# A change to a kernel

A Trainium2 kernel in raw Bass. Each change is traced through the code before it is run; then its result is given, and at the end why.

## The inputs

From the reference program:

~~~python
D_MODEL = 2048
BATCH = 1
SEQ = 256
DEPTH = 1
CHUNK = 64
MLSTM_HEADS = 8
MLSTM_WIDTH = D_MODEL
MLSTM_HEAD_DIM = MLSTM_WIDTH // MLSTM_HEADS
QK_CONV_WIDTH = 4
POOL_GROUPS = 4
POOL_WIDTH = D_MODEL // 2
POOL_GROUP_DIM = POOL_WIDTH // POOL_GROUPS
POOL_WINDOWS = (2, 4, 8, 16)
RMS_EPS = 1e-6
IN_SPLITS = (MLSTM_WIDTH, MLSTM_WIDTH, MLSTM_WIDTH, MLSTM_WIDTH, MLSTM_WIDTH,
             MLSTM_HEADS, MLSTM_HEADS, POOL_WIDTH, POOL_WIDTH, D_MODEL, D_MODEL)
IN_WIDTH = 5 * MLSTM_WIDTH + 2 * MLSTM_HEADS + 2 * POOL_WIDTH + 2 * D_MODEL
N_META = 16
D_MIX = D_MODEL
Q_BLOCK = 128
ROPE_THETA = 10000.0
A_HEADS = 8
A_QK_DIM = 64
A_V_DIM = 2 * A_QK_DIM
A_WIDTH = A_HEADS * A_V_DIM
B_HEADS = 8
B_Q_LORA = 512
B_KV_LORA = 256
B_NOPE = 128
B_ROPE = 64
B_V_DIM = 128
B_WIDTH = B_HEADS * B_V_DIM
A_Q_COLS = A_HEADS * 2 * A_QK_DIM
A_K_COLS = A_HEADS * 2 * A_QK_DIM
A_V_COLS = A_WIDTH
A_G_COLS = A_WIDTH
B_CQ_COLS = B_Q_LORA
B_CKV_COLS = B_KV_LORA
def setup_inputs(seed=0):
    out = dict(first_inputs(seed))
    for name, value in second_inputs(seed + 1).items():
        if name != "x":
            out[name + "_2"] = value
    return out
def setup_inputs(seed=0):
    import zlib
    import numpy as np
    out = dict(_drawn_inputs(seed))
    spreads = {}
    factors = {'mlstm_i_bias': 64.0,
     'qk_conv_b': 8.0,
     'mlstm_norm_w': 2.725,
     'attn_norm_w_2': 6.274,
     'diff_lambda_2': 2.871,
     'diff_subln_w_2': 32.357,
     'mla_q_norm_w_2': 8.0,
     'mla_kv_norm_w_2': 8.0,
     'final_norm_w_2': 8.195}
    for name, (base, spread) in spreads.items():
        noise = np.random.default_rng([zlib.crc32(name.encode()), seed]).standard_normal(out[name].shape)
        drawn = base * np.exp(spread * noise) if base else spread * noise
        out[name] = jnp.asarray(drawn.astype(out[name].dtype))
    for name, factor in factors.items():
        out[name] = (out[name] * factor).astype(out[name].dtype)
    return out
~~~

## The kernel

This version passes the check below. Parts that the changes do not touch are left out, as marked.

~~~python
import math
import numpy as np
import concourse.bass as bass
from concourse import mybir
F32 = mybir.dt.float32
F32R = mybir.dt.float32r
ACT = mybir.ActivationFunctionType
ALU = mybir.AluOpType
AX = mybir.AxisListType
P = 128
D = 2048
S = 256
# ... lines 13 to 15 left out
TOK = S // P
# ... lines 17 to 22 left out
COLS = 512
SLOT_KC = 2
SLOT = SLOT_KC * COLS
RING = 4
LEAD = 3
GROUP = KC // SLOT_KC
# ... lines 29 to 53 left out
FIRST, SLOTS = first_slots()
# ... lines 55 to 64 left out
    out, last = [], []
# ... lines 66 to 70 left out
        last = of
    return out
LAYOUTS = slot_layouts()
OUT_ORDER = (0, 2, 1, 3)
# ... lines 75 to 88 left out
SMALL, SMALL_W = packed((
# ... lines 90 to 94 left out
CONST, CONST_W = packed((
    ("ones", 128), ("dmask", S), ("inv", 64), ("rel", KEYS),
    ("slope", 8), ("cos", L2), ("sin", L2), ("rot", 128)))
def build_program(nc, ctx, x, meta, w_stream, w_gates, pool_w, small_in, const_in, post_w, final_w, out):
# ... lines 99 to 101 left out
    R_X, R_C, R_Y, R_Z, R_V, R_T = 51200, 86016, 118784, 152064, 168704, 185088
# ... lines 103 to 105 left out
    raw = [sb(f"raw{r}", [P, SLOT_KC, COLS], F32, r * KB4) for r in range(RING)]
    wh_at = [sb(f"wh{r}", [P, SLOT_W], F32R, RING * KB4 + r * 4 * SLOT_W) for r in range(RING)]
    wl_at = [sb(f"wl{r}", [P, SLOT_W], F32R, RING * KB4 + (RING + r) * 4 * SLOT_W) for r in range(RING)]
    def slot_view(slot, layout):
        first, pitch = layout
        return slot[:, first:first + SLOT_KC * pitch].rearrange("p (c n) -> p c n", n=pitch)[:, :, 0:COLS]
    xh = sb("xh", [P, KC * S + RAMP[KC]], F32R, R_X)
    xl = sb("xl", [P, KC * S + RAMP[KC]], F32R, R_X + 16640)
    def ramped(t):
        return lambda kc: t[:, kc * S + RAMP[kc]:(kc + 1) * S + RAMP[kc]]
    def headed(head, t):
        return lambda kc: head[:, kc, :] if kc < AT_HEAD else ramped(t)(kc)
# ... lines 118 to 121 left out
    def plain(t):
        return lambda kc: t[:, kc, :]
# ... lines 124 to 131 left out
    xn = sb("xn", [P, TOK, D], F32, R_Y)
    xsq = sb("xsq", [P, TOK, D], F32, R_C)
# ... lines 134 to 159 left out
    cqn = sb("cqn", [P, TOK, COLS], F32, R_T)
    sqs = sb("sqs", [P, COLS], F32, R_T + 4352)
    sqk = sb("sqk", [P, 2, L2], F32, R_T + 4352)
    diagk = sb("diagk", [P, L2], F32, R_T + 2 * 4352)
    stat = sb("stat", [P, 144], F32, T4)
    x2h = sb("x2h", [P, KC, L2], F32R, R_X)
    x2l = sb("x2l", [P, KC, L2], F32R, R_X + 17408)
    metan = sb("metan", [META, D], F32, R_V)
    metasq = sb("metasq", [META, D], F32, R_T)
# ... lines 169 to 176 left out
    qhalf = [qst[0], small[:, slice(*SMALL["lambda"])]]
# ... lines 178 to 198 left out
    yn = sb("yn", [P, TOK, D], F32, R_C)
    finalw = sb("finalw", [P, D], F32, R_C + 16384)
    yw = sb("yw", [P, COLS], F32, R_X)
    x1r = sb("x1r", [P, TOK, D], F32, R_Y)
    ps = nc.alloc_psum_tensor("ps", [P, 8, 512], F32)
    def sm(name, a=0, n=None):
        lo, hi = SMALL[name]
        return small[:, lo + a:lo + a + (n or hi - lo - a)]
    def cn(name, a=0, n=None, p=P):
        lo, hi = CONST[name]
        return const[0:p, lo + a:lo + a + (n or hi - lo - a)]
# ... lines 210 to 218 left out
    on = sb("on", [P, TOK, D], F32, R_Z)
    postw = sb("postw", [P, D], F32, R_T + 2 * 4352)
    xr = sb("xr", [P, TOK, D], F32, R_Y)
# ... lines 222 to 226 left out
    raw_in = [sem(f"raw_in{r}") for r in range(RING)]
# ... lines 228 to 230 left out
    s_tile = sem("first_tile_summed")
    psum_free = [sem("psum_free0"), sem("psum_free1")]
    def wait(eng, s, v):
        if not isinstance(v, int) or v > 0:
            eng.wait_ge(s, v)
    def group_numbers():
        at, outp = 0, {}
        for name, kinds, times in STAGES:
            outp[name] = at
            at += times * len(kinds)
# ... lines 241 to 252 stand in the diff
                if before:
                    before(k)
                if isinstance(n, int) and n + k == 0:
                    pe.wait_ge(s_first_low, 1)
                else:
                    wait(pe, split_done, n + k + 1)
            r = (ring + k) % RING
            layout = LAYOUTS[(n if like is None else like) + k]
            whr, wlr = slot_view(wh_at[r], layout), slot_view(wl_at[r], layout)
            def free(c, at):
                if k == 0 and c == 0:
                    for s, v, o in frees:
                        if o == at:
                            wait(pe, s, v)
            two = tokens and tokens.stop - tokens.start <= S
            js = range(1 if tiles else cols // P)
            by_columns = half and k in (0, kcs // SLOT_KC - 1)
            for c, j in [(c, j) for j in js for c in range(SLOT_KC)] if by_columns else [
                    (c, j) for c in range(SLOT_KC) for j in js]:
                kc = k * SLOT_KC + c
                if isinstance(n, int) and n + k == 0 and (c, j) == (1, 0):
                    pe.wait_ge(split_done, 1)
                a, z = kc == 0, kc == kcs - 1
                kc = chunk(kc)
                if tiles:
# ... lines 278 to 286 stand in the diff
                    free(c, j)
                    pe.matmul(out_at(j), whr[:, c, f], hi(kc)[:, tokens], start=st, stop=False,
                              skip_group_check=True)
                    pe.matmul(out_at(j), whr[:, c, f], lo(kc)[:, tokens], start=False, stop=False,
                              skip_group_check=True)
                    last = pe.matmul(out_at(j), wlr[:, c, f], hi(kc)[:, tokens], start=False, stop=z,
# ... lines 293 to 299 stand in the diff
    def turned_chunk(c):
        bank = (4, 6, 2, 4)[c // 4] + c % 4 // 2
        return ps[:, bank, (c % 2) * S:(c % 2) * S + S]
    def half_bank(parity):
        return lambda j: ps[:, 2 * parity + j // 2, (j % 2) * S:(j % 2) * S + S]
    def whole_bank(first, width=COLS):
        return lambda m: ps[:, first + m, 0:width]
    def banks(parity):
        return ps[:, 2 * parity:2 * parity + 2, :].rearrange("p b (j s) -> p (b j) s", j=2)
    def turned_out(t):
        bank = TURNED_BANK[t]
# ... lines 311 to 349 left out
    pair = {name: sem("pair_" + name) for name in (
        "queries", "scores_d", "scores_m", "max_d", "exp_d", "mix", "max_m", "exp_m", "turned_d", "kept_d",
        "sums_d", "squares", "mean", "rstd", "scale", "normed_d", "turned_m", "kept_m",
# ... lines 353 to 355 left out
    s_out_gated, s_out_high, s_out_low, s_final_w_in, s_x1_back, s_y_summed, s_y_squares, s_y_mean, s_y_rstd, s_y_scaled = (
        sem("out_gated"), sem("out_high"), sem("out_low"), sem("final_w_in"), sem("x1_back"), sem("y_summed"),
        sem("y_squares"), sem("y_mean"), sem("y_rstd"), sem("y_scaled"))
# ... lines 359 to 363 left out
    def _(sp):
        sp.dma_start(small[:, 0:SMALL_FIRST], small_in[:, 0:SMALL_FIRST]).then_inc(s_small, 16)
        for n in range(RING):
            q = slice(n * COLS, (n + 1) * COLS)
# ... lines 368 to 373 left out
        with sp.Fori(1, SLOTS // RING) as i:
            for r in range(RING):
                sp.wait_ge(split_done, i * RING + (r - RING + 1))
                sp.dma_start(raw[r][:, :, :], w_stream[bass.ds(i * RING + r, 1), :, :, :].rearrange(
                    "o p c n -> p (o c) n")).then_inc(raw_in[r], 16)
        for n in range(SLOTS - SLOTS % RING, SLOTS):
            sp.wait_ge(split_done, n - RING + 1)
            sp.dma_start(raw[n % RING][:, :, :], w_stream[n]).then_inc(raw_in[n % RING], 16)
        for c in range(6):
            m, q = c // 3, slice((1 + c % 3) * COLS, (2 + c % 3) * COLS)
            sp.wait_ge(s_y_scaled, c + 1)
            sp.dma_start(out[m * P:(m + 1) * P, q], yn[:, m, q]).then_inc(s_out, 16)
# ... lines 386 to 388 left out
    def _(pe):
# ... lines 390 to 397 left out
        def warm(n, bank=0):
            for _ in range(n):
# ... lines 400 to 411 left out
        def groups(name, i, moving, token_kinds=(), before=None, before_tile=None):
            kinds = dict((a, b) for a, b, _ in STAGES)[name]
# ... lines 414 to 417 left out
            for j, kind in enumerate(kinds):
                by_token = kind in token_kinds
                pe_group(pe, FIRST[name] + i * per + off,
                         [(psum_free[j % 2], FIRST_G[name] // 2 + i * (len(kinds) // 2) + j // 2, 0)],
                         whole_bank(2 * (j % 2)) if by_token else half_bank(j % 2), moving[kind],
                         [slice(m * P, (m + 1) * P) for m in range(TOK)] if by_token else None, slice(0, S),
                         kcs=slots_of(kind) * SLOT_KC, like=FIRST[name] + one * per + off,
                         first_tile_early=name == "WO" and not in_loop and (i, j) == (1, 1),
                         before_tile=before_tile if name == "WO" and not in_loop and (i, j) == (1, 1) else None, before=before and (lambda k, j=j, kind=kind: before(j, kind, k)))
# ... lines 427 to 444 left out
        for kc in range(KC):
# ... lines 446 to 475 left out
        def turn_of(h):
# ... lines 477 to 526 left out
        def merging(i):
            groups("MG", i, {"ga": X if isinstance(i, int) else XM, "pa": Y, "gb": XM, "pb": Z},
                   before=lambda j, kind, k: projected(i, kind, k))
# ... lines 530 to 543 left out
        for i in range(2):
            groups("WO", i, {"wo": (plain(mh), plain(ml))}, token_kinds=("wo",),
                   before=lambda j, kind, k: merged_there(i, j, k), before_tile=x2_ahead)
# ... lines 547 to 580 left out
        pe_group(pe, n, [(psum_free[0], uses[0], 0)], whole_bank(0), X2, xtok, None, before=x2_there,
                 tile_order=[(k, [m]) for m in range(TOK) for k in range(2)] + [(k, range(TOK)) for k in range(2, GROUP)],
                 before_tile=x2_tile)
# ... lines 584 to 616 left out
        for stage in ("AK", "AV"):
            for j in range(2):
                pe_group(pe, FIRST[stage] + j * GROUP, both(), whole_bank(0, L2), X2, None, slice(0, L2), half=s_keys_half,
                         before=lambda k: second(stage, j, k))
                used(0, 1)
        for j in range(2):
            pe_group(pe, FIRST["AQ"] + j * GROUP, [(psum_free[j], uses[j], 0)], half_bank(j), X2, None,
                     slice(META, L2), before=lambda k: second("AQ", j, k))
            used(j)
        n = FIRST["UQ"]
        for j in range(3):
            pe_group(pe, n, [(psum_free[j], uses[j], 0)] if j < 2 else [(s_avn, 2, 0)], half_bank(j),
                     (plain(cqh), plain(cql)), None, slice(0, S), kcs=4, ring=n % RING)
# ... lines 630 to 632 left out
        n = FIRST["UKV"]
        for j in range(2):
            pe_group(pe, n, [(s_uk_kept, 1, 2)] if j else both(), lambda f: ps[:, UK_BANKS[j][f], 0:L2],
                     (plain(ckh), plain(ckl)), None, slice(0, L2), kcs=2, ring=n % RING)
# ... lines 637 to 644 left out
        for j in range(2):
            pe_group(pe, n, [(s_uk_kept, 3, 1)] if j else [(s_uk_kept, 2, 0), (s_rotation_used, 1, 2)],
                     whole_bank(UV_BANK[j]), (plain(ckh), plain(ckl)),
                     [slice(t * P, (t + 1) * P) for t in range(3)], None, kcs=2, ring=n % RING)
            n += 1
        def scores(p, odd):
            pe.wait_ge(pair["queries"], p * 4 + 4)
            for c in range(2):
                for t, (lo, w) in enumerate(((0, K0), (K0, L2))):
                    last = pe.matmul(ps[:, 2 + c, lo:lo + w], qhalf[c][:, t * P:(t + 1) * P],
                                     ak[:, bass.ds(p, 1), 0:w].rearrange("p o s -> p (o s)"), start=True, stop=True)
            last.then_inc(pair["scores_d"], 1)
            for t, (lo, w) in enumerate(((0, K0), (K0, L2))):
                pe.matmul(ps[:, 4, lo:lo + w], qst[1][:, t * P:(t + 1) * P],
                          kn[:, bass.ds(p, 1), 0:w].rearrange("p o s -> p (o s)"), start=True, stop=False)
                last = pe.matmul(ps[:, 4, lo:lo + w], qrot[odd][:, t * P:(t + 1) * P], kpe[:, 0:w],
                                 start=False, stop=True)
            last.then_inc(pair["scores_m"], 1)
        def turned(w, s):
            for at, lo in ((0, 0), (P, K0), (2 * P, K0 + P)):
                turn(ps[:, 5, at:at + P], w[:, lo:lo + P])
            for at, lo in ((0, P), (P, K0 + 2 * P)):
                last = turn(ps[0:META, 6, at:at + P], w[:, lo:lo + META])
# ... lines 668 to 675 left out
        def turn_gated(t):
# ... lines 677 to 685 left out
            for c in range(4):
                for m in range(TOK):
                    last = turn(turned_out(t)[:, c, m * P:(m + 1) * P],
                                gates[:, 4 * OUT_ORDER[t] + c, m * P:(m + 1) * P])
# ... lines 690 to 721 left out
        def gate_group(q):
            pe_group(pe, FIRST["G"] + q * GROUP, [(s_gsum, q, 0)] if not isinstance(q, int) or q else [],
                     whole_bank(0), X2, xtok, None, ring=FIRST["G"] % RING, like=FIRST["G"] + GROUP,
                     before=lambda k: attention(q, k))
# ... lines 726 to 728 left out
        with pe.Fori(1, 3) as q:
            gate_group(q)
        gate_group(3)
        for j in range(4):
            def out_there(k):
                if j == 0:
                    if k < 2:
                        quarter(H, k, 0)
                    if ("w2", k) in TURNED_AT:
                        turn_gated(TURNED_AT.index(("w2", k)))
# ... lines 739 to 745 stand in the diff
            if name in breaks:
                breaks[name]()
                prev = None
            end = FIRST[STAGES[at + 1][0]] if at + 1 < len(STAGES) and STAGES[at + 1][0] in breaks else SLOTS
            per = sum(map(slots_of, kinds))
            n0 = FIRST[name]
            def body(i, prev):
                off = 0
                for j, kind in enumerate(kinds):
                    here = n0 + i * per + off
                    for k in range(slots_of(kind)):
# ... lines 757 to 762 left out
                        if not isinstance(i, int) or here + k + LEAD < end:
                            like = n0 + (i if isinstance(i, int) else 1) * per + off + k + LEAD
                            split(here + k + LEAD, (n0 + off + k + LEAD) % RING, LAYOUTS[like])
# ... lines 766 to 784 left out
    def _(act):
        def drain():
            act.drain()
        def split(n, r, layout):
            act.wait_ge(raw_in[r], 16 * slot_turn(n, r) + 16)
            wait(act, slots_done, n - RING + 1)
            act.activation(slot_view(wh_at[r], layout), raw[r][:, :, :], ACT.Copy).then_inc(wh_done, 1)
        act.sem_inc(s_head_kept, 1)
        act.dma_start(xn[:, 1, 0:COLS], x[P:2 * P, 0:COLS]).then_inc(s_x[0], 16)
        def x_squares(m, h):
            q = slice(h * 1024, h * 1024 + 1024)
            act.wait_ge(s_x[2 * h + 1], 2 * 16)
            act.activation(xsq[:, m, q], xn[:, m, q], ACT.Square, scale=D ** -0.5,
                           accum_out=stat[:, 4 + 2 * m + h:5 + 2 * m + h])
            act.drain().then_inc(s_x_squares, 1)
        def high_parts(hi, b, name, s, halves=(0, 1)):
            for p in (2 * b + half for half in halves):
                for c in (2 * p, 2 * p + 1):
                    last = act.activation(hi(c), turned_chunk(c), ACT.Copy,
                                          scale=sm(name, c, 1))
                last.then_inc(s, 1)
        def x_high_parts(b, halves=(0, 1)):
            act.wait_ge(s_x_turned, b + 1)
            high_parts(ramped(xh), b, "norm_pre", s_x_high, halves)
# ... lines 809 to 818 left out
        def out_squares(q, m):
            act.activation(work[1][:, 0:2, :].rearrange("p a s -> p (a s)"), ps[:, 2 * (q % 2) + m, :], ACT.Square,
                           accum_out=stat[:, 12 + 4 * m + q:13 + 4 * m + q])
            act.drain()
        def y_squares(q, m):
            act.wait_ge(s_y_summed, 2 * q + m + 1)
            act.activation(sqs[:, :], yn[:, m, q * COLS:(q + 1) * COLS], ACT.Square, scale=D ** -0.5,
                           accum_out=stat[:, 12 + 4 * m + q:13 + 4 * m + q])
            act.drain().then_inc(s_y_squares, 1)
        def evac(kind, k, i, j, done):
            if kind == "qk":
                q = i * 2 + j
                if k == 1:
# ... lines 832 to 835 left out
                    for jj in range(4):
                        last = act.activation(
                            work[0][:, jj, :], work[1][:, jj, :], ACT.Identity,
                            bias=small[:, bass.ds(SMALL["conv_b"][0] + q * 4 + jj, 1)],
                            scale=small[:, bass.ds(SMALL["conv_w"][0] + q * 16 + 4 * jj + 3, 1)])
# ... lines 841 to 844 left out
            if kind == "v" and k == 0:
                act.wait_ge(slots_done, done)
                q = i * 2 + j
                for m in range(TOK):
                    last = act.activation(
                        vn[:, m, 2 * q * VW:2 * (q + 1) * VW].rearrange("p (h d) -> p h d", h=2)[:, :, 0:HD],
                        ps[:, 2 * j + m, :].rearrange("p (h d) -> p h d", h=2), ACT.Copy,
                        scale=stat[:, 2 + m:3 + m])
# ... lines 853 to 874 left out
            if kind == "ckv" and k == 0:
                act.wait_ge(slots_done, done)
                act.wait_ge(s_ckv_kept, 1)
                act.activation(sqk[:, :, :], ckvf[:, 0:2, :], ACT.Square).then_inc(s_cks, 1)
# ... lines 879 to 920 left out
        def quarter(p, k, odd, late):
# ... lines 922 to 929 left out
            if k == 0:
                if first >= 1 and not late:
                    act.wait_ge(pair["scale"], p)
                    for m in range(TOK):
                        act.activation(oall[:, bass.ds(p - 1, 1), m * P:(m + 1) * P].rearrange("p o s -> p (o s)"),
                                       ps[:, 7, m * P:(m + 1) * P], ACT.Copy,
                                       scale=stat[:, b1 + 24 + m:b1 + 25 + m])
# ... lines 937 to 939 left out
                    for m in range(TOK):
                        act.activation(oall[:, bass.ds(p + H - 1, 1), m * P:(m + 1) * P].rearrange("p o s -> p (o s)"),
                                       ps[:, 6, m * P:(m + 1) * P], ACT.Copy,
                                       scale=stat[:, b1 + 32 + m:b1 + 33 + m])
                    act.drain().then_inc(pair["normed_m"], 1)
                if here and late:
                    act.wait_ge(pair["max_d"], p + 1)
                    exps([(sbd[:, c, lo:lo + w], stat[:, b + 4 + 2 * t + c:b + 5 + 2 * t + c],
                           stat[:, b + 8 + 2 * t + c:b + 9 + 2 * t + c], 0.125)
                          for t, (lo, w) in enumerate(((0, K0), (K0, L2))) for c in range(2)], p, pair["exp_d"])
            if k == 2 and here and late:
                act.wait_ge(pair["max_m"], p + 1)
                exps([(pm[odd][:, lo:lo + w], stat[:, b + 28 + t:b + 29 + t], stat[:, b + 30 + t:b + 31 + t],
                       MLA_SCALE) for t, (lo, w) in enumerate(((0, K0), (K0, L2)))], p, pair["exp_m"])
# ... lines 954 to 957 left out
            if k == 3 and here and not late:
                act.wait_ge(pair["sums_d"], p + 1)
                for m in range(TOK):
                    act.activation(ond[:, m, :], ps[:, 7, m * P:(m + 1) * P], ACT.Square,
                                   scale=stat[:, b + 12 + 2 * m:b + 13 + 2 * m],
                                   accum_out=stat[:, b + 18 + m:b + 19 + m])
                act.drain().then_inc(pair["squares"], 1)
                keep(pair["kept_m"], pair["turned_m"])
        def attend(kind, k, i, j):
# ... lines 967 to 976 left out
            if kind == "wo" and i == 0 and j == 0 and k == 4:
                act.wait_ge(s_meta, 16)
                act.wait_ge(s_merged, 4)
                act.activation(metasq[:, :], metan[:, :], ACT.Square, accum_out=stat[0:META, 24:25])
# ... lines 981 to 991 left out
            if kind == "v" and i == 1 and j == 0 and k == 2:
# ... lines 993 to 996 left out
                act.activation(rows[:, 1, :], rows[:, 1, :], ACT.Exp, scale=-1.0)
                drain()
                act.activation(rows[:, 1, :], rows[:, 1, :], ACT.Ln, bias=1.0).then_inc(s_gate_log, 1)
            if kind == "v" and i == 1 and j == 0 and k == 5:
                act.wait_ge(s_gate_scanned, 1)
                act.activation(rows[:, 2, :], rows[:, 2, :], ACT.Exp, scale=-1.0).then_inc(s_gate_bound, 1)
# ... lines 1003 to 1023 left out
        def head_squares(h):
            act.wait_ge(s_head_denominator, h + 1)
            for m in range(TOK):
                act.activation(hn[:, m, :], ps[:, 6 + m, 0:HD], ACT.Square,
                               scale=stat[:, 2 + m:3 + m], accum_out=stat[:, 4 + m:5 + m])
            act.drain().then_inc(s_head_squares, 1)
        def x1_squares(c):
            m, q = c // 2, slice(c % 2 * 1024, c % 2 * 1024 + 1024)
            act.wait_ge(s_x1, 4 * (c % 2) + m + 3)
            act.activation(work[0][:, :, :].rearrange("p a s -> p (a s)"), xr[:, m, q], ACT.Square,
                           scale=D ** -0.5, accum_out=stat[:, 44 + c:45 + c])
# ... lines 1035 to 1038 left out
        def between():
            n = FIRST["CKQ"]
            act.wait_ge(s_tile, 1)
            out_squares(3, 0)
            act.drain().then_inc(s_out_squares, 1)
            for t in range(LEAD):
                split(n + t, (n + t) % RING, LAYOUTS[n + t])
# ... lines 1046 to 1053 left out
        def x2_first_high(m):
            act.wait_ge(s_x2_turned, m + 1)
            t = slice(m * P, (m + 1) * P)
            for c in range(4):
                last = act.activation(x2h[:, c, META:L2][:, t], turned_chunk(c)[:, t], ACT.Copy,
                                      scale=sm("attn_norm", c, 1))
                if c % 2:
                    last.then_inc(s_x2_high, 1)
        def attend_late(kind, k, i, j):
            if kind == "g":
                quarter(i * 2 + k // 4, k % 4, k // 4, True)
            if kind == "w2" and i == 0 and j == 0 and k < 2:
                quarter(H, k, 0, True)
            if kind == "g" and isinstance(i, int) and i == 3 or kind == "w2" and i == 0 and j == 0:
                for turn, b in enumerate(OUT_ORDER):
                    if (kind, k) == TURNED_AT[turn]:
                        act.wait_ge(s_out_turned, turn + 1)
# ... lines 1071 to 1078 stand in the diff
            act.activation(yn[:, m, q], yn[:, m, q], ACT.Copy, scale=stat[:, 22 + m:23 + m]).then_inc(s_y_scaled_too, 1)
            act.wait_ge(s_y_scaled_too, m + 1)
            act.dma_start(out[m * P:(m + 1) * P, q], yn[:, m, q]).then_inc(s_out, 16)
    @block.vector
    def _(dve):
        tt, ts, stt = dve.tensor_tensor, dve.tensor_scalar, dve.scalar_tensor_tensor
        def drain():
            dve.drain()
        def split(n, r, layout):
            dve.wait_ge(wh_done, n + 1)
            tt(slot_view(wl_at[r], layout), raw[r][:, :, :], slot_view(wh_at[r], layout).bitcast(F32),
               ALU.subtract).then_inc(split_done, 1)
        dve.sem_inc(s_y, 1)
        def low_parts(lo, hi, b, name, s_high, s, halves=(0, 1), ahead=0):
            for p in (2 * b + half for half in halves):
                dve.wait_ge(s_high, p + 1 + ahead)
                for c in (2 * p, 2 * p + 1):
                    last = stt(out=lo(c), in0=turned_chunk(c), scalar=sm(name, c, 1),
                               in1=hi(c).bitcast(F32), op0=ALU.mult, op1=ALU.subtract)
                last.then_inc(s, 1)
        def x_mean():
            dve.wait_ge(s_x_squares, 4)
            for m in range(TOK):
                ts(stat[:, m:m + 1], stat[:, 4 + 2 * m:5 + 2 * m], stat[:, 5 + 2 * m:6 + 2 * m], EPS,
                   ALU.add, ALU.add).then_inc(s_x_mean, 1)
        def r0_diagonal():
            dve.wait_ge(s_rstd, TOK)
            for m in range(TOK):
                ts(diag0[:, m * P:(m + 1) * P], ident, stat[:, 2 + m:3 + m], None, ALU.mult)
            dve.drain().then_inc(s_r0_diagonal, 1)
        def x_low_parts(b, halves=(0, 1)):
            low_parts(ramped(xl), ramped(xh), b, "norm_pre", s_x_high, s_x_low, halves)
# ... lines 1111 to 1121 left out
        def split_high_low(hi, lo, src, s):
            dve.tensor_copy(hi, src)
            drain()
            tt(lo, src, hi.bitcast(F32), ALU.subtract).then_inc(s, 1)
        def y_sum(q, m):
            c = slice(q * COLS, (q + 1) * COLS)
            tt(yn[:, m, c], ps[:, 2 * (1 - q % 2) + m, :], x1r[:, m, c], ALU.add).then_inc(s_y_summed, 1)
        def evac(kind, k, i, j, done):
            if kind == "qk":
# ... lines 1131 to 1138 left out
                if k in (2, 3, 4):
# ... lines 1140 to 1142 left out
                    for jj in range(4):
                        stt(out=work[0][:, jj, sh:S], in0=work[1][:, jj, 0:S - sh],
                                   scalar=small[:, bass.ds(SMALL["conv_w"][0] + q * 16 + 4 * jj + 3 - sh, 1)],
                                   in1=work[0][:, jj, sh:S], op0=ALU.mult, op1=ALU.add)
# ... lines 1147 to 1173 left out
            if kind == "u":
                u = upad
                if k == 0:
# ... lines 1177 to 1180 left out
                    tt(wa[:, :, 1:], u[:, :, 1:], u[:, :, :-1], ALU.add)
                    drain()
                if k == 1:
                    tt(wb[:, 2 - 2 * i:, 3:], wa[:, 2 - 2 * i:, 3:], wa[:, 2 - 2 * i:, 1:-2], ALU.add)
                    drain()
                if k == 2 and i == 1:
                    tt(wa[:, :, 7:], wb[:, :, 7:], wb[:, :, 3:-4], ALU.add)
                    drain()
                    tt(wb[:, 2:, 15:], wa[:, 2:, 15:], wa[:, 2:, 7:-8], ALU.add)
                    drain()
                if k == 3:
                    for gg, win in enumerate((wa, wb)):
                        f = slice(2 * gg, 2 * gg + 2)
# ... lines 1194 to 1238 left out
            if kind == "wo" and k == 1:
# ... lines 1240 to 1243 left out
                tt(on[:, :, c], ps[:, 2 * j:2 * j + 2, :],
                   postw[:, c].unsqueeze(1).to_broadcast([P, TOK, COLS]), ALU.mult).then_inc(psum_free[j], 1)
            if kind == "cq":
                if k == 3:
                    dve.wait_ge(s_cqs, 1)
                    ts(stat[:, 36:38], stat[:, 36:38], 1.0 / COLS, EPS, ALU.mult, ALU.add).then_inc(s_cqm, 1)
# ... lines 1250 to 1275 left out
            if kind == "w2" and k == 3:
                q = i * 2 + j
                dve.wait_ge(s_y_squares, 2 * q + 2)
# ... lines 1279 to 1286 left out
        def gates_scaled(i):
            dve.wait_ge(slots_done, FIRST["G"] + (i + 1) * GROUP)
# ... lines 1289 to 1309 left out
        def quarter(p, k, odd, late):
# ... lines 1311 to 1314 left out
            if k == 0 and not late:
                if first >= 1:
                    dve.wait_ge(pair["rstd"], p)
                    stt(out=stat[:, b1 + 24:b1 + 26], in0=stat[:, b1 + 12:b1 + 16].rearrange("p (t c) -> p t c", c=2)[:, :, 0],
                        scalar=0.8, in1=stat[:, b1 + 22:b1 + 24], op0=ALU.mult, op1=ALU.mult).then_inc(pair["scale"], 1)
                if here:
# ... lines 1321 to 1328 left out
                    ts(stat[:, b + 4:b + 8], stat[:, b:b + 4], -0.125, None, ALU.mult).then_inc(pair["max_d"], 1)
# ... lines 1330 to 1342 left out
            if k == 1 and late:
                if here:
# ... lines 1345 to 1351 left out
                    ts(stat[:, b + 28:b + 30], stat[:, b + 26:b + 28], -MLA_SCALE, None, ALU.mult).then_inc(
                        pair["max_m"], 1)
            if k == 3 and here and not late:
# ... lines 1355 to 1357 left out
                ts(stat[:, b + 20:b + 22], stat[:, b + 18:b + 20], 1.0 / P, EPS, ALU.mult, ALU.add).then_inc(
                    pair["mean"], 1)
        def attend(kind, k, i, j):
# ... lines 1361 to 1391 left out
            if kind == "wo" and j == 0:
                if i == 0 and k == 6:
                    dve.wait_ge(s_meta_squares, 1)
                    ts(stat[0:META, 24:25], stat[0:META, 24:25], 1.0 / D, EPS, ALU.mult, ALU.add).then_inc(s_meta_mean, 1)
                if i == 1 and k == 0:
                    dve.wait_ge(s_meta_rstd, 1)
                    ts(metan[:, :], metan[:, :], stat[0:META, 25:26], None, ALU.mult).then_inc(s_meta_normed, 1)
# ... lines 1399 to 1406 left out
            if kind == "ak" and j == 0 and k == 1:
# ... lines 1408 to 1411 left out
                dve.tensor_reduce(stat[:, 40:42], lt, AX.X, ALU.add).then_inc(s_l1, 1)
# ... lines 1413 to 1417 left out
            if kind == "ak" and j == 0 and k == 3:
                dve.wait_ge(s_cksum, 1)
                ts(stat[:, 30:33], ps[:, 5, 0:3], 1.0 / S, EPS, ALU.mult, ALU.add).then_inc(s_ckm, 1)
# ... lines 1421 to 1440 left out
            if kind == "av" and j == 0 and k == 5:
# ... lines 1442 to 1446 left out
                tt(kpe[:, :], kpe[:, :], f, ALU.add).then_inc(s_kpe, 1)
# ... lines 1448 to 1463 left out
            if kind == "uk" and j == 1 and k == 0:
# ... lines 1465 to 1470 left out
                tt(qp[:, :, :], qp[:, :, :], work[2][:, :, :], ALU.add).then_inc(s_qp, 1)
# ... lines 1472 to 1487 left out
            if kind == "v" and i == 1 and j == 0 and k == 3:
# ... lines 1489 to 1495 left out
                dve.tensor_tensor_scan(rows[:, 3, :], rows[:, 5, :], rows[:, 2, :], 0.0, ALU.add, ALU.add)
# ... lines 1497 to 1499 left out
                dve.tensor_tensor_scan(rows[:, 1, :], rows[:, 5, :], rows[:, 4, :], 0.0, ALU.add, ALU.max)
                drain()
                tt(rows[:, 2, :], rows[:, 3, :], rows[:, 1, :], ALU.add)
                ts(rows[:, 0, :], rows[:, 1, :], -1.0, None, ALU.mult)
# ... lines 1504 to 1508 left out
            if kind in ("o", "z"):
                h = i * 2 + j
                if k == 1:
                    dve.wait_ge(s_head_scores, h + 1)
                    dve.wait_ge(s_bound_in, h * 16 + 16)
                    for st in range(TOK):
                        w = S - st * P
                        stt(out=darg[:, st * S:st * S + w], in0=mrow[:, st * P:S],
                            scalar=stat[:, bass.ds(h + 32 + 8 * st, 1)], in1=cn("dmask", 0, w),
                            op0=ALU.add, op1=ALU.min)
# ... lines 1519 to 1532 left out
        def head_divided(h, k):
# ... lines 1534 to 1542 left out
            if k == 5:
                dve.wait_ge(s_head_squares, h + 1)
                ts(stat[:, 6:8], stat[:, 4:6], 1.0 / HD, EPS, ALU.mult, ALU.add).then_inc(s_head_mean, 1)
            if k == 6:
# ... lines 1547 to 1549 left out
                for m in range(TOK):
                    ts(hn[:, m, :], ps[:, 6 + m, 0:HD], stat[:, 10 + m:11 + m], None, ALU.mult)
# ... lines 1552 to 1563 left out
        def x1_rows(m, pieces):
            dve.wait_ge(s_out_rstd, m + 1)
            for q in pieces:
                c = slice(q * COLS, (q + 1) * COLS)
                stt(out=xr[:, m, c], in0=on[:, m, c], scalar=stat[:, 22 + m:23 + m], in1=xr[:, m, c],
                    op0=ALU.mult, op1=ALU.add).then_inc(s_x1, 1)
        def between():
            c3 = slice(3 * COLS, D)
            def mean(m):
                dve.wait_ge(s_out_squares, 4 + m)
                ts(stat[:, 20 + m:21 + m], stat[:, 15 + 4 * m:16 + 4 * m], 1.0 / D, stat[:, 34 + m:35 + m], ALU.mult,
                   ALU.add).then_inc(s_out_mean, 1)
# ... lines 1576 to 1580 left out
            def x2_first_low(m):
                t = slice(m * P, (m + 1) * P)
# ... lines 1583 to 1589 left out
            n = FIRST["CKQ"]
            dve.wait_ge(s_x_again, 16)
            dve.wait_ge(s_out_squares, 3)
            for m in range(TOK):
                dve.tensor_reduce(stat[:, 34 + m:35 + m], stat[:, 12 + 4 * m:15 + 4 * m], AX.X, ALU.add)
            drain()
            ts(stat[:, 34:36], stat[:, 34:36], 1.0 / D, EPS, ALU.mult, ALU.add)
# ... lines 1597 to 1599 left out
            split(n, n % RING, LAYOUTS[n])
            split(n + 1, (n + 1) % RING, LAYOUTS[n + 1])
# ... lines 1602 to 1609 left out
            split(n + 2, (n + 2) % RING, LAYOUTS[n + 2])
# ... lines 1611 to 1620 left out
                for turn in range(2):
                    if (kind, k) == GATED_AT[turn]:
                        out_gated(turn)
                if (kind, k) == ("w2", 1):
                    gate(3)
                    out_gated(3)
        run(dve, split, evac, attend, attend_late, {"CKQ": between})
        dve.wait_ge(s_y_squares, 6)
        for m in range(TOK):
            dve.tensor_reduce(stat[:, 26 + m:27 + m], stat[:, 12 + 4 * m:15 + 4 * m], AX.X, ALU.add)
# ... lines 1631 to 1647 stand in the diff
                ts(yn[:, m, c], yw[:, :] if q == 3 else yn[:, m, c], stat[:, 22 + m:23 + m], None,
                   ALU.mult).then_inc(s_y_scaled, 1)
    @block.gpsimd
    def _(pool):
        pool.memset(vn[:, :, :].rearrange("p m (h d) -> p m h d", h=H)[:, :, :, HD:VW], 1.0).then_inc(s_set, 1)
        half = sm("half", 0, 2)
        pool.wait_ge(s_small_rest, 16)
        for m in range(TOK):
            pool.wait_ge(s_x_mean, m + 1)
            pool.tensor_tensor(stat[:, 2 + m:3 + m], stat[:, m:m + 1], half[:, 0:1], ALU.pow).then_inc(s_rstd, 1)
# ... lines 1658 to 1661 left out
        def rstd(h):
            pool.wait_ge(s_head_mean, h + 1)
            pool.tensor_tensor(stat[:, 8:10], stat[:, 6:8], half, ALU.pow).then_inc(s_head_rstd, 1)
        def set_heads(hi, lo, s):
            pool.tensor_copy(hi[:, :, :], climbing(xh))
            pool.tensor_copy(lo[:, :, :], climbing(xl))
# ... lines 1668 to 1688 left out
        pool.wait_ge(slots_done, FIRST["WO"])
# ... lines 1690 to 1694 left out
        pool.tensor_tensor(stat[0:META, 25:26], stat[0:META, 24:25], sm("half", 0, 1)[0:META, :], ALU.pow).then_inc(s_meta_rstd, 1)
        for m in range(TOK):
            pool.wait_ge(s_out_mean, m + 1)
            pool.tensor_tensor(stat[:, 22 + m:23 + m], stat[:, 20 + m:21 + m], half[:, 0:1], ALU.pow).then_inc(s_out_rstd, 1)
# ... lines 1699 to 1701 left out
        pool.tensor_tensor(stat[:, 28:30], stat[:, 26:28], half, ALU.pow).then_inc(s_x1_rstd, 1)
# ... lines 1703 to 1707 left out
        const3 = sm("half", 0, 3)
        pool.wait_ge(s_cqm, 1)
        pool.tensor_tensor(stat[:, 38:40], stat[:, 36:38], half, ALU.pow).then_inc(s_cqr, 1)
        pool.wait_ge(s_ckm, 1)
        pool.tensor_tensor(stat[:, 33:36], stat[:, 30:33], const3, ALU.pow).then_inc(s_ckr, 1)
        def set_queries(p):
# ... lines 1714 to 1716 left out
            for b in range(2):
                r = slice(64 * b, 64 * b + 64)
# ... lines 1719 to 1721 left out
        def set_rotated(t, odd):
            r = slice(64 * odd, 64 * odd + 64)
# ... lines 1724 to 1726 left out
        def pair_rstd(p, odd):
            b = 64 + 40 * odd
            pool.wait_ge(pair["mean"], p + 1)
            pool.tensor_tensor(stat[:, b + 22:b + 24], stat[:, b + 20:b + 22], half, ALU.pow).then_inc(pair["rstd"], 1)
# ... lines 1731 to 1754 left out
        pool.dma_start(finalw[:, :], final_w).then_inc(s_final_w_in, 16)
        pair_rstd(H - 1, 1)
        pool.wait_ge(pair["sums_m"], H)
        pool.dma_start(x1r[:, :, :], x1_dram).then_inc(s_x1_back, 16)
        for m in range(TOK):
            pool.wait_ge(s_y_mean, m + 1)
            pool.tensor_tensor(stat[:, 22 + m:23 + m], stat[:, 20 + m:21 + m], half[:, 0:1], ALU.pow).then_inc(s_y_rstd, 1)
def small_array(v):
    a = np.zeros((P, SMALL_W), np.float32)
    def put(name, m):
        lo, hi = SMALL[name]
        a[:m.shape[0], lo:hi] = m
# ... lines 1767 to 1778 left out
    put("half", np.full((P, 4), -0.5))
# ... lines 1780 to 1786 left out
def const_array():
    a = np.zeros((P, CONST_W), np.float32)
    def put(name, m):
        lo, hi = CONST[name]
# ... lines 1791 to 1803 left out
    half = 32
# ... lines 1805 to 1815 left out
def stream_array(v):
# ... lines 1817 to 1821 left out
    q, k, vv, o, z, _, _, u, zb, ga, gb = (groups(w_in[:, a:b]) if b - a >= COLS else None
# ... lines 1823 to 1868 left out
~~~

## The check

Each version is built for the chip and then run in the instruction-level simulator with its race detector on. The run must end, and the outputs must be finite and agree with the reference within bounds. A version can fail by a data race, a semaphore race, a deadlock, NaN or inf, wrong values, a read of memory that it has not written, or a refusal by the build. The simulator fills memory that was never written with NaN and refuses most reads of bytes that still belong to an earlier tile. The race detector takes semaphore waits and drains, with what follows from them, as order. Queue order serves between TensorE's matmuls and transposes, except in the row-tile case below; on another engine it does not order a compute instruction's write after an earlier compute instruction's read, whatever the distance. It also counts as data races, when nothing orders them, two engines on one PSUM bank and 32-partition quadrant, reads included; two matmuls from different row tiles of one tiling mode into one bank and quadrant; and two Pool instructions in which different Q7 cores both read or both write the same 16 partitions, the cores being counted from each operand's start partition. A wait on an engine's compute instruction covers its earlier compute instructions. Most reads of SBUF or PSUM bytes last written under another tensor's name are refused, padding included.

## Change 1, to the kernel above

~~~diff
--- before.py
+++ after.py
@@ -241,12 +241,15 @@
         return outp
     FIRST_G = group_numbers()
     def pe_group(pe, n, frees, out_at, moving, tiles, tokens, ring=0, kcs=KC, cols=COLS, before=None,
-                 chunk=lambda kc: kc, first_tile_early=False, like=None, half=None, tile_order=None, before_tile=None):
+                 chunk=lambda kc: kc, first_tile_early=False, like=None, half=None, last_halves=False, tile_order=None, before_tile=None):
         hi, lo = moving
         steps = [(k, range(len(tiles)) if tiles else [0]) for k in range(kcs // SLOT_KC)]
         if first_tile_early:
             steps = steps[:-RING] + [(k, [m]) for m in range(len(tiles)) for k, _ in steps[-RING:]]
-        for k, turn_of in tile_order or steps:
+        last_steps = []
+        if last_halves:
+            steps, last_steps = steps[:-RING], [(k, [1], slice(h * S, h * S + S)) for h in range(2) for k, _ in steps[-RING:]]
+        for k, turn_of, part in [(k, turn_of, slice(0, cols)) for k, turn_of in tile_order or steps] + last_steps:
             if before_tile and len(turn_of) == 1:
                 before_tile(k, turn_of[0])
             if turn_of[0] == 0:
@@ -278,9 +281,11 @@
                     for m in turn_of:
                         o, t = out_at(m), tiles[m]
                         free(c, m)
-                        pe.matmul(o, hi(kc)[:, t], whr[:, c, 0:cols], start=a, stop=False)
-                        pe.matmul(o, hi(kc)[:, t], wlr[:, c, 0:cols], start=False, stop=False)
-                        last = pe.matmul(o, lo(kc)[:, t], whr[:, c, 0:cols], start=False, stop=z)
+                        o = o[:, part]
+                        pe.matmul(o, hi(kc)[:, t], whr[:, c, part], start=a, stop=False)
+                        pe.matmul(o, hi(kc)[:, t], wlr[:, c, part], start=False, stop=False)
+                        last = pe.matmul(o, lo(kc)[:, t], whr[:, c, part], start=False,
+                                         stop=z and part.stop == cols)
                 else:
                     f = slice(j * P, (j + 1) * P)
                     st = a and (j % 2 == 0 or not two)
@@ -293,7 +298,7 @@
                                      skip_group_check=True)
                     if by_columns and k > 0 and (c, j) == (SLOT_KC - 1, 1):
                         last.then_inc(half, 1)
-            if not tiles or turn_of[-1] == len(tiles) - 1:
+            if not tiles or turn_of[-1] == len(tiles) - 1 and part.stop == cols:
                 last.then_inc(slots_done, 1)
             elif first_tile_early and k == kcs // SLOT_KC - 1:
                 last.then_inc(s_tile, 1)
@@ -739,7 +744,7 @@
                     pe.wait_ge(s_out_low, k // 2 + 1)
             pe_group(pe, FIRST["W2"] + j * GROUP, [(s_y_summed, 2 * (j - 1), 0)] if j >= 2 else [(s_gsum, 4, 0) if j else (pair["max_m"], H, 0)],
                      whole_bank(2 * (1 - j % 2)), (plain(oh), plain(ol)), [slice(0, P), slice(P, S)], None,
-                     ring=FIRST["W2"] % RING, before=out_there, first_tile_early=j == 3, chunk=lambda kc: OUT_ORDER[kc // 4] * 4 + kc % 4)
+                     ring=FIRST["W2"] % RING, before=out_there, first_tile_early=j == 3, last_halves=j == 3, chunk=lambda kc: OUT_ORDER[kc // 4] * 4 + kc % 4)
     def run(eng, split, evac, attend, attend_late, breaks):
         prev = None
         for at, (name, kinds, times) in enumerate(STAGES):
@@ -1071,8 +1076,17 @@
                         act.activation(oh[:, 4 * b:4 * b + 4, :], turned_out(turn), ACT.Copy,
                                        scale=sm("subln") if b < 2 else 1.0).then_inc(s_out_high, 1)
         run(act, split, evac, attend, attend_late, {"CKQ": between})
+        def half_squares(h):
+            act.wait_ge(s_y_summed, 2 * 3 + 2 + h)
+            act.activation(sqs[:, h * S:h * S + S], yn[:, 1, 3 * COLS + h * S:3 * COLS + h * S + S], ACT.Square, scale=D ** -0.5,
+                           accum_out=stat[:, 30 + h:31 + h])
+            act.drain().then_inc(s_y_squares, 1)
         for m in range(TOK):
-            y_squares(3, m)
+            if m == 0:
+                y_squares(3, m)
+            else:
+                half_squares(0)
+                half_squares(1)
             act.wait_ge(s_y_rstd, m + 1)
             act.wait_ge(s_y_weighted, 3)
             q = slice(0, COLS)
@@ -1631,17 +1645,28 @@
         drain()
         ts(stat[:, 26:28], stat[:, 26:28], EPS, None, ALU.add)
         drain()
+        def weighted_half(h):
+            c = slice(3 * COLS + h * S, 3 * COLS + h * S + S)
+            tt(yn[:, 1, c], ps[:, 1, h * S:h * S + S], x1r[:, 1, c], ALU.add).then_inc(s_y_summed, 1)
+            drain()
+            tt(yw[:, h * S:h * S + S], yn[:, 1, c], finalw[:, c], ALU.mult)
         for m in range(TOK):
             if m == 0:
                 dve.wait_ge(s_tile, 2)
+                y_sum(3, m)
+                drain()
+                tt(yw[:, :], yn[:, m, 3 * COLS:D], finalw[:, 3 * COLS:D], ALU.mult)
             else:
+                dve.wait_ge(s_tile, 3)
+                weighted_half(0)
+                dve.wait_ge(s_y_squares, 2 * 3 + 2)
+                ts(stat[:, 27:28], stat[:, 27:28], stat[:, 30:31], None, ALU.add)
+                drain()
                 dve.wait_ge(slots_done, SLOTS)
-            y_sum(3, m)
-            drain()
-            tt(yw[:, :], yn[:, m, 3 * COLS:D], finalw[:, 3 * COLS:D], ALU.mult)
-            dve.wait_ge(s_y_squares, 2 * 3 + m + 1)
-            ts(stat[:, 20 + m:21 + m], stat[:, 15 + 4 * m:16 + 4 * m], stat[:, 26 + m:27 + m], None,
-               ALU.add).then_inc(s_y_mean, 1)
+                weighted_half(1)
+            dve.wait_ge(s_y_squares, 2 * 3 + 1 + 2 * m)
+            q = 31 if m else 15
+            ts(stat[:, 20 + m:21 + m], stat[:, q:q + 1], stat[:, 26 + m:27 + m], None, ALU.add).then_inc(s_y_mean, 1)
             dve.wait_ge(s_y_rstd, m + 1)
             for q in range(1, 4):
                 c = slice(q * COLS, (q + 1) * COLS)
~~~

### Trace

**Step 1. Hunks in order.**
- `pe_group` gains `last_halves`. The last RING steps become `(k, [1], slice(h * S, h * S + S))`, and the loop carries a third value, `part`.
- The token-tile matmuls take `o[:, part]`, `whr[:, c, part]` and `wlr[:, c, part]`. `stop` becomes `z and part.stop == cols`.
- The `slots_done` increment also needs `part.stop == cols`; otherwise the `s_tile` branch is tried.
- The W2 call sets `last_halves=j == 3`; its out_at is `whole_bank(2 * (1 - j % 2))`.
- ACT: `half_squares(h)` replaces `y_squares(3, 1)`. It touches `sqs`, `stat[:, 30:32]`, `s_y_summed` and `s_y_squares`.
- DVE: `weighted_half(h)` reads `ps[:, 1, ...]` and writes halves of `yn` and `yw`. There is a new wait `s_tile >= 3`, and `stat[:, 27:28]` is updated in place.

**Step 2. Do groups without `last_halves` keep their behaviour?**
There `part` is `slice(0, cols)`, so `whr[:, c, part]` equals the old `whr[:, c, 0:cols]`. `o[:, part]` is the whole `o`, because the visible token groups use `whole_bank(...)` with width COLS = 512 and the default `cols` of 512. `part.stop == cols` is always true, so `stop` and `slots_done` are as before. The call with `tile_order` takes the same path. The `elif first_tile_early` branch is reached only where it was reached before. These groups are unchanged.

**Step 3. The step list for W2, j = 3.**
`kcs // SLOT_KC` is 8. After `first_tile_early` the steps are (0..3, both tiles), (4..7, [0]), (4..7, [1]). The right side of `steps, last_steps = steps[:-RING], [...]` is evaluated before the names are rebound, so `steps[-RING:]` is still (4..7, [1]). The result has these parts:
- (0..3, both), 512 columns wide;
- (4..7, [0]), 512 wide;
- (4..7, [1], 0:256);
- (4..7, [1], 256:512).

Every k-chunk of tile 1 still reaches every column once, each with three products. Nothing is dropped or doubled. `start=a` holds only at kc = 0, at full width, so `first_mm` clears bank 1 once and sets the bits of all 512 columns. Both halves then accumulate correctly. No wrong value comes from here.

**Step 4. Are the weight slots still held while half 1 reads them?**
Half 1 re-reads the slots of k = 4..7. Their `slots_done` increments come only at `turn_of[-1] == 1 and part.stop == 512`, which is in the half 1 pass. The four last ring slots are therefore released only then, and they are the last of the stream. For k = 4..6 the increments follow each step of half 1, giving 8 for the group, so `slots_done` reaches SLOTS as before. DVE's `wait_ge(slots_done, SLOTS)` can be met.

**Step 5. When does `s_tile` reach 3?**
WO raises it to 1, which `between()` waits for. In W2 j = 3, step (7, [0]) fails the first condition and enters the `elif`, giving 2. Step (7, [1], 0:256) has `turn_of[-1] == 1`, but `part.stop` is 256, so the first condition is false and the `elif` raises it to 3. Step (7, [1], 256:512) takes `slots_done`. The values 2 and 3 match DVE's waits, so nothing hangs here.

**Step 6. Semaphore values on the tail.**
`s_y_summed` is 6 before the tail. DVE raises it to 7 in `y_sum(3, 0)`, to 8 in `weighted_half(0)` and to 9 in `weighted_half(1)`. ACT waits 7 in `y_squares(3, 0)`, then 8 and 9 from `2 * 3 + 2 + h`. `s_y_squares` goes to 7, 8 and 9. DVE waits 7 for m = 0, 8 before the `stat[:, 27:28]` update, and 9 from `2 * 3 + 1 + 2`. Each wait has its producer ahead of it: ACT's half 0 needs only DVE's half 0, which needs only `s_tile` 3. There is no cycle.

**Step 7. Is `yw` ordered between tiles and halves?**
The m = 0 scaling reads `yw` in `ts(yn[:, m, c], yw[:, :] if q == 3 ...)`. The m = 1 write into `yw` comes after `drain()` in `weighted_half(0)`, and the drain orders it after that read. The final read of both halves follows `wait_ge(s_y_rstd, 2)`. Pool raises that after `s_y_mean`, which is incremented by a DVE instruction later than both `yw` writes. A wait on a compute instruction covers its engine's earlier compute instructions, so this closes.

**Step 8. The statistics.**
`stat[:, 30:31]` and `stat[:, 31:32]` are written through `accum_out`, followed by `act.drain().then_inc(s_y_squares, 1)`. DVE reads column 30 after count 8 and column 31 after count 9. The update of column 27 is followed by `drain()` before its next read. The old use of 30:33 belongs to `s_ckm`/`s_ckr`, far earlier. The sum is reduced columns + EPS + half 0 + half 1, which is the right mean. `sqs` halves are disjoint and drained. Operands are legal: each DVE add has one PSUM input, fp32.

**Step 9. Which bank does DVE read while half 1 is being multiplied?**
With j = 3, `2 * (1 - j % 2)` is 0, so `whole_bank(0)` puts tile m in bank m. Tile 1 is `ps[:, 1, 0:512]`. The halves are columns 0:256 and 256:512 of that one 2 KiB bank, on all 128 partitions.

DVE does `dve.wait_ge(s_tile, 3)` and then `tt(yn[:, 1, c], ps[:, 1, 0:256], x1r[:, 1, c], ALU.add)`. The `s_tile` increment rides on the last half 0 matmul. It orders this read after half 0 only. Right behind it on PE's queue come the half 1 matmuls: 4 slots × 2 chunks × 3 = 24 of them into `ps[:, 1, 256:512]`.

Does anything hold those 24 back until DVE has read? `before_tile` is not passed for W2. `before` runs only where `turn_of[0] == 0`. `free(c, m)` waits only at k == 0 and c == 0, whereas these steps have k = 4..7. No PE wait on `s_y_summed >= 8` stands anywhere in the printed loop. Does DVE wait for them? Its `wait_ge(slots_done, SLOTS)` comes after `weighted_half(0)`. So nothing orders the read against the half 1 writes.

The byte ranges are disjoint, but the Trainium skill's PSUM page states that a TensorE write and a VectorE read in one bank and one 32-partition quadrant collide, disjoint columns included, and asks for a guard by bank and quadrant. All four quadrants are shared here, and the check counts this as a data race.

**Step 10. Comparison with the tile 0 read, and the open group.**
The tile 0 read after `s_tile >= 2` is in bank 0 while PE works on bank 1, so that overlap is clean. Only the new split within a bank breaks this. In addition, half 0's last matmul has `stop=False`, so DVE reads a bank whose group is still open. The PSUM page allows a synchronised read of a partial sum; whether the group check objects is not shown, and the verdict does not rest on it.

**Step 11. Weighing.**
Step list, counts, sums and `yw` order all hold. The certain fault is the unordered pair from step 9: DVE's `ps[:, 1, 0:256]` read against PE's writes to `ps[:, 1, 256:512]`, with no wait in either direction on any schedule. The forecast is a data race by PSUM bank conflict.

Verdict before the run: it fails with a data race (chance of passing: 4 in 100).

### Result

The version failed with a data race.

~~~text
PsumBankConflict: PSUM bank conflict (core 0): DVE READ(ps) and the earlier PE WRITE(ps) both use PSUM bank 1, partitions 0-31, and nothing orders them: the earlier instruction is PE instruction #10267 and engine DVE is only synchronized with PE instructions through #10256.
Prior Instruction I-8800 :  PE Matmult out=[dt.float32@ps_set+768:[[4096, 128], [1, 256]]] in=[dt.float32r@wl3_60_set+768:[[1088, 128], [1, 256]], dt.float32r@oh_135_set+1920:[[4096, 128], [1, 128]]] start_tensor_calc=False stop_tensor_calc=False tile_size=(128, 128) tile_position=(0, 0) 
Current Instruction I-13029 : DVE TensorTensor wait:S[first_tile_summed]>=3 out=[dt.float32@yn_137_set+3584:[[4096, 128], [1, 256]]] in=[dt.float32@ps_set+512:[[4096, 128], [1, 256]], dt.float32@x1r_140_set+3584:[[4096, 128], [1, 256]]] op=AluOpType.add  update:S[y_summed]++1
~~~

## Trying a fix

Step 9 found this fault. Current is DVE's add reading `ps` bank 1 after `s_tile` 3; prior is PE's half 1 matmul (`ps_set+768`) there, #10267, beyond the synchronized #10256. A repair must separate the banks: bank 4 permits the overlap, whereas a PE wait would serialize read and multiplication.

~~~diff
--- before.py
+++ after.py
@@ -244,11 +244,12 @@
                  chunk=lambda kc: kc, first_tile_early=False, like=None, half=None, last_halves=False, tile_order=None, before_tile=None):
         hi, lo = moving
+        parts = [slice(0, cols)] * (len(tiles) if tiles else 1)
+        if last_halves:
+            tiles = tiles + tiles[-1:]
+            parts = [slice(0, cols), slice(0, S), slice(S, 2 * S)]
         steps = [(k, range(len(tiles)) if tiles else [0]) for k in range(kcs // SLOT_KC)]
         if first_tile_early:
             steps = steps[:-RING] + [(k, [m]) for m in range(len(tiles)) for k, _ in steps[-RING:]]
-        last_steps = []
-        if last_halves:
-            steps, last_steps = steps[:-RING], [(k, [1], slice(h * S, h * S + S)) for h in range(2) for k, _ in steps[-RING:]]
-        for k, turn_of, part in [(k, turn_of, slice(0, cols)) for k, turn_of in tile_order or steps] + last_steps:
+        for k, turn_of in tile_order or steps:
             if before_tile and len(turn_of) == 1:
                 before_tile(k, turn_of[0])
@@ -282,9 +283,10 @@
                         o, t = out_at(m), tiles[m]
                         free(c, m)
+                        part = parts[m]
                         o = o[:, part]
                         pe.matmul(o, hi(kc)[:, t], whr[:, c, part], start=a, stop=False)
                         pe.matmul(o, hi(kc)[:, t], wlr[:, c, part], start=False, stop=False)
                         last = pe.matmul(o, lo(kc)[:, t], whr[:, c, part], start=False,
-                                         stop=z and part.stop == cols)
+                                         stop=z)
                 else:
                     f = slice(j * P, (j + 1) * P)
@@ -744,5 +746,5 @@
                     pe.wait_ge(s_out_low, k // 2 + 1)
             pe_group(pe, FIRST["W2"] + j * GROUP, [(s_y_summed, 2 * (j - 1), 0)] if j >= 2 else [(s_gsum, 4, 0) if j else (pair["max_m"], H, 0)],
-                     whole_bank(2 * (1 - j % 2)), (plain(oh), plain(ol)), [slice(0, P), slice(P, S)], None,
+                     lambda m: ps[:, 2 * (1 - j % 2) + m if m < TOK else 4, 0:COLS], (plain(oh), plain(ol)), [slice(0, P), slice(P, S)], None,
                      ring=FIRST["W2"] % RING, before=out_there, first_tile_early=j == 3, last_halves=j == 3, chunk=lambda kc: OUT_ORDER[kc // 4] * 4 + kc % 4)
     def run(eng, split, evac, attend, attend_late, breaks):
@@ -1648,5 +1650,5 @@
         def weighted_half(h):
             c = slice(3 * COLS + h * S, 3 * COLS + h * S + S)
-            tt(yn[:, 1, c], ps[:, 1, h * S:h * S + S], x1r[:, 1, c], ALU.add).then_inc(s_y_summed, 1)
+            tt(yn[:, 1, c], ps[:, 4 if h else 1, h * S:h * S + S], x1r[:, 1, c], ALU.add).then_inc(s_y_summed, 1)
             drain()
             tt(yw[:, h * S:h * S + S], yn[:, 1, c], finalw[:, c], ALU.mult)
~~~

Half 1 becomes a third tile in bank 4 with its own start and stop, so bank 1 is closed when `s_tile` reaches 3. Eight `slots_done` increments remain. The `split_done` wait of this group orders bank 4 after the printed attention work on DVE and, through `wh_done`, on ACT. The risk is a left-out line that still reads bank 4 during the last group, which is unlikely; a pass is expected. Chance of passing: 86 in 100.

The patched version passed the check.

The run confirms that the bank conflict is gone; on a chip the patched version was not run. The patch cures the fault: half 1 has its own bank 4, so read and multiplication may still overlap. In exchange, k = 0..3 of tile 1 take 24 more, narrower matmuls. "A repair must separate the banks" is false: a PE wait for `s_y_summed` 8 before half 1 would order the pair too.

## Why change 1 failed

The rule, in the check and in the Trainium skill's PSUM page, goes by bank and quadrant, so disjoint columns do not help. In the first kernel `dve.wait_ge(slots_done, SLOTS)` stood before the read of tile 1, so no matmul into that bank was left to run.

On a chip such a pair can collide when the two accesses overlap: that page measured a collision error and wrong read data for such pairs. This kernel on a chip is not run.

The trace in hindsight. The forecast was right, decided by step 9; its 24 matmuls recount correctly.

Slips:
- Step 4: "For k = 4..6 ... giving 8" counts seven with k = 0..3; k = 4..7 gives the eight.
- Step 6: half 0 "needs only `s_tile` 3" is false. DVE first passes `s_y_squares` 7 and `s_y_rstd` 1, and ACT first passes `s_y_rstd` 1, which Pool raises on a printed line, and `s_y_weighted` 3, whose increments stand on left-out lines.
- Step 8: "each DVE add has one PSUM input" is false; the adds on `stat` have none.

Step 10's open-group doubt is not settled by this run, which stopped at this read with the bank conflict. In the patched version each half has its own start and ends with `stop=z`, so the doubt falls away.

To carry over. When a tile's result is split so that VectorE or ScalarE reads one part while TensorE still computes the rest, check that the parts lie in different PSUM banks or quadrants, or that a wait orders the read against the remaining matmuls; disjoint columns do not suffice.
